# A change to a kernel

A Trainium2 kernel in raw Bass. Each change is traced through the code before it is run; then its result is given, and at the end why.

## The inputs

From the reference program:

~~~python
D_MODEL = 1024
BATCH = 1
SEQ = 256
DEPTH = 2
N_MIXERS = 2
N_CONV_LAYERS = (DEPTH + 1) // 2
N_ATTN_LAYERS = DEPTH // 2
D_FF = 2816
CONV_WIDTH = 3
HEAD_DIM = 64
N_HEADS = D_MODEL // HEAD_DIM
DILATION_GROUPS = ((128, 1), (512, 4), (2048, 16))
N_GROUPS = len(DILATION_GROUPS)
BLOCK = 128
N_BUCKETS = 32
MAX_EXACT = N_BUCKETS // 2
MAX_DISTANCE = 2048
RMS_EPS = 1e-6
NEG_INF = -1e30
DEPTH_2 = 1
RET_HEADS = 4
RET_DK = 128
RET_DV = D_MODEL // RET_HEADS
GDN_HEADS = 4
GDN_DK = 128
GDN_DV = D_MODEL // GDN_HEADS
CHUNK = 64
CONV_K = 4
N_GROUPS_2 = 4
EXPERTS_PER_GROUP = 4
TOP_K = 2
D_FF_EXPERT = 512
ROPE_BASE = 10000.0
NORM_EPS = 1e-6
L2_EPS = 1e-6
N_MOD = 6
RET_QK = RET_HEADS * RET_DK
RET_V = RET_HEADS * RET_DV
GDN_QK = GDN_HEADS * GDN_DK
GDN_V = GDN_HEADS * GDN_DV
IN_WIDTHS = (RET_QK, RET_QK, RET_V, RET_V, GDN_QK, GDN_QK, GDN_V, GDN_V, GDN_HEADS, GDN_HEADS, D_MODEL, D_MODEL)
D_IN = sum(IN_WIDTHS)
F32 = jnp.float32
_drawn_inputs = setup_inputs
def setup_inputs(seed=0):
    out = dict(first_inputs(seed))
    for name, value in second_inputs(seed + 1).items():
        if name != "x":
            out[name + "_2"] = value
    return out
def setup_inputs(seed=0):
    import zlib
    import numpy as np
    out = dict(_drawn_inputs(seed))
    spreads = {}
    factors = {'attn_q_gain': 7.848,
     'attn_k_gain': 7.566,
     'mod_b_2': 4.138,
     'norm_mix_w_2': 8.0,
     'gdn_a_log_2': 4.455,
     'gdn_dt_bias_2': 3.543,
     'gdn_norm_w_2': 8.0,
     'norm_ffn_w_2': 8.0,
     'b_group_2': 8.0,
     'b_router_2': 33.427}
    for name, (base, spread) in spreads.items():
        noise = np.random.default_rng([zlib.crc32(name.encode()), seed]).standard_normal(out[name].shape)
        drawn = base * np.exp(spread * noise) if base else spread * noise
        out[name] = jnp.asarray(drawn.astype(out[name].dtype))
    for name, factor in factors.items():
        out[name] = (out[name] * factor).astype(out[name].dtype)
    return out
~~~

## The kernel

This version passes the check below. Parts that the changes do not touch are left out, as marked.

~~~python
from contextlib import ExitStack
import numpy as np
import concourse.bass as bass
from concourse import mybir
F32 = mybir.dt.float32
F32R = mybir.dt.float32r
ALU = mybir.AluOpType
ACT = mybir.ActivationFunctionType
AX_X = mybir.AxisListType.X
P = 128
T = 256
TT = T // P
D = 1024
KT = D // P
# ... lines 15 to 17 left out
EXPERTS, D_EXP = 16, 512
# ... lines 19 to 31 left out
SPLIT = 3
# ... lines 33 to 36 left out
for _name, _n in (("ffn0", U_FFN), ("conv", U_CONV), ("conv_out", U_OUT), ("ffn1", U_FFN), ("ffn2", U_FFN),
                  ("att", U_ATT), ("att_out", U_OUT), ("ffn3", U_FFN), ("mix", U_MIX), ("mix_out", U_OUT),
                  ("moe", 3 * N_MOE)):
# ... lines 40 to 43 left out
for _name, _n in (("ffn1", 16), ("mix", 16), ("ffn2", 16), ("conv", 24), ("nmix2", 8), ("nffn2", 8), ("c", 8),
                  ("qgain", 3), ("kgain", 3)):
# ... lines 46 to 48 left out
for _name, _n in (("modb", 48), ("taps", 64)):
# ... lines 50 to 62 left out
def build(nc, a, out):
    with ExitStack() as ctx:
# ... lines 65 to 82 left out
        AT, COUNTER = {}, {}
# ... lines 84 to 88 left out
        def S(name):
            name = COUNTER.get(name, name)
            if name not in sems:
                sems[name] = ctx.enter_context(nc.semaphore(name))
            return sems[name]
        def sb(name, shape, dt=F32, scope=ctx):
            return scope.enter_context(nc.sbuf_tensor(name, shape, dt))
# ... lines 96 to 101 left out
        with ExitStack() as sc:
            e_hi = [sb(f"e_hi{i}", [P, 4, P], F32R, sc) for i in range(2)]
            e_lo = [sb(f"e_lo{i}", [P, 4, P], F32R, sc) for i in range(2)]
            hid0_hi, hid0_lo = sb("hid0_hi", [P, 4, T], F32R, sc), sb("hid0_lo", [P, 4, T], F32R, sc)
# ... lines 106 to 108 left out
        ps = ctx.enter_context(nc.psum_tensor("ps", [P, 8, 512], F32))
        GU = [(0, 1), (2, 3)]
        ACC = [4, 5, 6, 7]
        moe_rows = nc.dram_tensor("expert_rows", (2 * T, D), F32, kind="Internal")
# ... lines 113 to 118 left out
            m["prod"] = [sb(f"{tag}_prod{i}", [P, 512], F32, sc) for i in range(2)]
# ... lines 120 to 210 left out
        with ExitStack() as sc:
            xg1_hi, xg1_lo = sb("xg1_hi", [P, KT, T], F32R, sc), sb("xg1_lo", [P, KT, T], F32R, sc)
            with ExitStack() as s2:
                xtok_hi, xtok_lo = sb("xtok_hi", [P, TT, D], F32R, s2), sb("xtok_lo", [P, TT, D], F32R, s2)
# ... lines 215 to 222 stand in the diff
                rw_hi, rw_lo = sb("rw_hi", [P, KT, 20], F32R, s2), sb("rw_lo", [P, KT, 20], F32R, s2)
            ysb_all = sb("ysb", [P, TT, D], F32, sc)
            ysb = [ysb_all[:, i, :] for i in range(2)]
# ... lines 226 to 228 left out
            slot_no = sb("slot_no", [P, T], F32, sc)
            moe_cols = sb("moe_cols", [P, 24], F32, sc)
# ... lines 231 to 235 left out
            key, place = sb("key", [P, 15], F32, sc), sb("place", [P, 15], F32, sc)
            order = sb("order", [P, 15], mybir.dt.int32, sc)
            table, perm = sb("table", [P, 15, 15], F32, sc), sb("perm", [P, 15, 15], F32, sc)
            slot_of, place2, weight2 = (sb(f"by_rank{i}", [P, TT, 15], F32, sc) for i in range(3))
            slot_info = sb("slot_info", [P, TT, 15, 4], F32R, sc)
            winfo, dinfo, weight = (sb(f"by_block{i}", [P, 18], F32, sc) for i in range(3))
            dest = sb("dest", [P, 18], mybir.dt.uint32, sc)
# ... lines 243 to 248 left out
        ident = sb("ident", [P, P])
# ... lines 250 to 281 left out
        def round_ahead(act, first, units=(0, 1)):
# ... lines 283 to 285 left out
        def split_ahead(dve, first, units=(0, 1)):
# ... lines 287 to 289 left out
        def round_unit(act, u, it=None, per=0):
# ... lines 291 to 296 left out
            nc.scalar.activation(hi[u % SPLIT][:, :], raw[raw_slot(u)][:, :], ACT.Copy).then_inc(S("hi_ready"), 1)
        def split_unit(dve, u, it=None, per=0):
# ... lines 299 to 301 left out
            nc.vector.tensor_tensor(lo[u % SPLIT][:, :], raw[raw_slot(u)][:, :], hi[u % SPLIT][:, :].bitcast(F32),
                                    ALU.subtract).then_inc(S("lo_ready"), 1)
# ... lines 304 to 310 left out
        def product(dst, w_hi, w_lo, x_hi, x_lo, start, stop):
            nc.tensor.matmul(dst, w_hi, x_hi, start=start, stop=False, skip_group_check=True)
            nc.tensor.matmul(dst, w_hi, x_lo, start=False, stop=False, skip_group_check=True)
            return nc.tensor.matmul(dst, w_lo, x_hi, start=False, stop=stop, skip_group_check=True)
        def out_unit(pe, u, o_hi, o_lo, k0, first, last, it=None, per=0, between=None):
            pe_wait_unit(pe, u, it, per)
            w_hi = hi[u % SPLIT][:, :].rearrange("p (k n) -> p k n", k=2)
            w_lo = lo[u % SPLIT][:, :].rearrange("p (k n) -> p k n", k=2)
            order = [(k, t) for t in range(TT) for k in range(2)] if last else [(k, t) for k in range(2) for t in range(TT)]
            for step, (k, t) in enumerate(order):
                for n in range(2):
                    if between and (step, n) in between:
                        between[step, n]()
                    ts, ns = slice(t * P, t * P + P), slice(n * 512, n * 512 + 512)
# ... lines 325 to 329 left out
        def tok_unit(pe, u, half, banks, fresh=None, it=None, per=0, between=None):
            pe_wait_unit(pe, u, it, per)
            w_hi = hi[u % SPLIT][:, :].rearrange("p (k n) -> p k n", k=4)
            w_lo = lo[u % SPLIT][:, :].rearrange("p (k n) -> p k n", k=4)
            by_tile = fresh is not None
            for t, k in [(t, k) for t in range(TT) for k in range(4)] if by_tile else [(t, k) for k in range(4) for t in range(TT)]:
                kk, ts = 4 * half + k, slice(t * P, t * P + P)
                if between and (t, k) == (0, 2):
                    between()
                if by_tile and k % 2 == 0:
                    wait_tile_pair(pe, fresh, t, kk // 2)
# ... lines 341 to 350 left out
        def feat_unit(pe, u, bank, turn=None):
            pe_wait_unit(pe, u)
            w_hi = hi[u % SPLIT][:, :].rearrange("p (k n) -> p k n", k=KT)
            w_lo = lo[u % SPLIT][:, :].rearrange("p (k n) -> p k n", k=KT)
# ... lines 355 to 391 left out
        TILE_PARTS = [(half, t) for half in range(2) for t in range(TT)]
# ... lines 393 to 407 left out
        def tiles_act(act, n, gain, next_unit, ahead):
            for i, (half, t) in enumerate(TILE_PARTS):
                ts = slice(t * P, t * P + P)
# ... lines 411 to 421 left out
        def tile_dve(dve, n, half, t, gain):
            i, ts = TILE_PARTS.index((half, t)), slice(t * P, t * P + P)
# ... lines 424 to 449 left out
        def turn_pe(pe, n, src, ready, counts):
            for t in range(TT):
                pe.wait_ge(S(ready), AT.get(ready, 0) + counts[t])
# ... lines 453 to 467 left out
        def turn_dve(dve, n, pairs=range(0, KT, 2)):
            for k in pairs:
# ... lines 470 to 472 left out
                nc.vector.tensor_tensor(xT_lo[:, k:k + 2, :], val[:, k:k + 2, :], xT_hi[:, k:k + 2, :].bitcast(F32),
                                        ALU.subtract).then_inc(S("xT_ready"), 1)
# ... lines 475 to 493 left out
        def ffn_sp(sp, f, w_in, w_out, mod_src=None, mod_ring=None, mod_n=0):
# ... lines 495 to 512 left out
            def step(i, it):
# ... lines 514 to 517 left out
                if f.mod is not None and it is not None:
# ... lines 519 to 522 left out
                    for v in range(2):
                        sp.dma_start(mod_ring[b][:, :, v * 256:v * 256 + 256],
                                     src[:, :, bass.ds(it * 256 + vec[v] * D, 256)]).then_inc(S(f"mod_loaded{b}"), 16)
# ... lines 526 to 555 left out
        def ffn_dve(dve, f, mod_ring=None, mod_part=None, mod_acc=None, mod_n=0, beside_second=None):
            m = f.mem
            def modulation(i, it):
                b = i - f.peel
                dve.wait_ge(S(f"mod_loaded{b}"), it * 32 + (mod_n * 128 + 32))
                for k in range(4):
                    kk = 4 * b + k
# ... lines 563 to 591 left out
                    ins = nc.vector.scalar_tensor_tensor(m["prod"][b][:, c], ps[:, GU[b][t], 256:512], rstd[:, t:t + 1], m["silu"][b][:, c],
                                                         ALU.mult, ALU.mult)
# ... lines 594 to 606 left out
        def ffn_pe(pe, f, then=None, after_first=None):
# ... lines 608 to 623 left out
                        last = nc.tensor.transpose(ps[:, GU[b][0], k * T + t * P:k * T + t * P + P], m["prod"][b][:, c:c + P], ident[:, :])
# ... lines 625 to 1273 left out
        def level_ty_pe(pe, lv):
# ... lines 1275 to 1277 left out
            for t in range(TT):
# ... lines 1279 to 1284 left out
                else:
                    heads(lambda hd, c: nc.tensor.matmul(ps[:, 6 + t, c], ybuf[:, t, hd, :], invT[:, t, hd, :], start=True, stop=True,
                                                         skip_group_check=True)).then_inc(S("gd_ty"), 1)
        INV_DONE = LEVELS - 1
        def gdn_w_pe(pe):
            pe.wait_ge(S("gd_upd1"), INV_DONE)
            pe.wait_ge(S("gd_kg"), 2)
            heads(lambda hd, c: nc.tensor.matmul(ps[:, 4, c], gqk[:, 1, 1, hd, :], invT[:, 1, hd, :], start=True, stop=True,
                                                 skip_group_check=True)).then_inc(S("gd_w"), 1)
        def gdn_u_pe(pe):
# ... lines 1295 to 1297 left out
            for t in range(TT):
                for hd in range(RH):
                    ins = nc.tensor.matmul(wide(4 + 2 * t + hd // 2, hd), invT[:, t, hd, :], gv[:, t, hd, :], start=True, stop=True,
                                           skip_group_check=True)
                ins.then_inc(S("gd_u"), 1)
        def gdn_state_pe(pe):
            pe.wait_ge(S("gd_u_copy0"), AT["gd_u_copy0"] + 2)
            for hd in range(RH):
                ins = nc.tensor.matmul(wide(4 + hd // 2, hd), gqk[:, 0, 1, hd, :], u_sb[0][:, hd, :], start=True, stop=True,
                                       skip_group_check=True)
# ... lines 1308 to 1310 left out
            for hd in range(RH):
                ins = nc.tensor.matmul(wide(6 + hd // 2, hd), dec[:, 0, hd, :], u_sb[0][:, hd, :], start=True, stop=True,
                                       skip_group_check=True)
# ... lines 1314 to 1338 left out
        def ret_scores_pe(pe, hp):
# ... lines 1340 to 1343 left out
            for i in range(2):
                q, k = qrT[:, 0, 2 * hp + i, :], qrT[:, 1, 2 * hp + i, :]
                nc.tensor.matmul(ps[:, 2 + i, 0:T], k[:, 0:P], q, start=True, stop=True, skip_group_check=True)
                nc.tensor.matmul(ps[:, 2 + i, T:T + P], k[:, P:T], q[:, P:T], start=True, stop=True,
                                 skip_group_check=True).then_inc(S(f"ret_score{hp}"), 1)
# ... lines 1349 to 1566 left out
        def merged_hi_act(act, hf):
            if hf:
                wait_used(act, mix_u(N_HALF - 1))
            for b in range(2):
                act.wait_ge(S("mo_turned"), 2 * hf + b + 1)
                nc.scalar.activation(xT_hi[:, 4 * hf + 2 * b:4 * hf + 2 * b + 2, :].rearrange("p k t -> p (k t)"), ps[:, 2 + b, :],
                                     ACT.Copy).then_inc(S("mo_hi"), 1)
        def mix_proj_dve(dve):
# ... lines 1575 to 1591 left out
            for m in range(8):
                split_unit(dve, U0["mix"] + m)
                if m == 3:
                    dve.wait_ge(S("wab_hi"), 1)
                    nc.vector.tensor_tensor(wab_lo[:, :, :], wab[:, :, :], wab_hi[:, :, :].bitcast(F32), ALU.subtract).then_inc(S("wab_lo"), 1)
# ... lines 1597 to 1673 left out
            def then(ins):
                steps[0] += 1
                ins.then_inc(S("gd_small"), 1)
                dve.wait_ge(S("gd_small"), AT["gd_small"] + steps[0])
# ... lines 1678 to 1700 left out
        def gdn_l2_dve(dve):
# ... lines 1702 to 1716 left out
            nc.vector.tensor_tensor(row(GLD, 4), row(GL, 4), row(GC, 4), ALU.subtract).then_inc(S("gd_gld"), 1)
            for t in range(TT):
                dve.wait_ge(S("gd_gb"), AT["gd_gb"] + t + 1)
                for hd in range(RH):
                    i = t * RH + hd
                    nc.vector.tensor_scalar(dec[:, t, hd, :], ps[:, 4 + t, hd * P:hd * P + P], sm[:, GC, i:i + 1], 0.0,
                                            ALU.subtract, ALU.max).then_inc(S("gd_rel"), 1)
# ... lines 1724 to 1782 left out
        def rope_dve(dve, x, c):
# ... lines 1784 to 1795 left out
            nc.vector.tensor_tensor(dst[:, :, :, c, :].rearrange("p t h d -> p (t h) d"),
                                    rtmp[:, 0, :, :, :].rearrange("p t h d -> p (t h) d"),
                                    rtmp[:, 1, :, :, :].rearrange("p t h d -> p (t h) d"),
                                    ALU.add if c else ALU.subtract).then_inc(S("rope_done"), 1)
# ... lines 1800 to 1809 left out
        def gdn_vnew_dve(dve):
            dve.wait_ge(S("gd_u_copy1"), AT["gd_u_copy1"] + 2)
            dve.wait_ge(S("gd_ws"), AT["gd_ws"] + 1)
            for b in range(2):
                nc.vector.tensor_tensor(flat(vnew[:, 2 * b:2 * b + 2, :]), flat(u_sb[1][:, 2 * b:2 * b + 2, :]), ps[:, 4 + b, :],
                                        ALU.subtract).then_inc(S("gd_vnew"), 1)
# ... lines 1816 to 1845 left out
        def merged_lo_dve(dve, hf):
            for b in range(2):
                ks = slice(4 * hf + 2 * b, 4 * hf + 2 * b + 2)
                dve.wait_ge(S("mo_hi"), 2 * hf + b + 1)
                nc.vector.tensor_tensor(xT_lo[:, ks, :].rearrange("p k t -> p (k t)"), ps[:, 2 + b, :],
                                        xT_hi[:, ks, :].rearrange("p k t -> p (k t)").bitcast(F32), ALU.subtract).then_inc(S("mo_lo"), 1)
        DOUBLE = {1: 0, 6: 1, 11: 2}
        N_POS = EXPERTS
        SINGLES = [n for n in range(1, N_POS) if n not in DOUBLE]
        RANK = {n: DOUBLE[n] if n in DOUBLE else len(DOUBLE) + SINGLES.index(n) for n in range(1, N_POS)}
        BLOCKS, GUU, DNU, N_BLOCKS = {}, {}, {}, 0
        for _n in range(N_POS):
            BLOCKS[_n] = (N_BLOCKS, N_BLOCKS + 1) if _n == 0 or _n in DOUBLE else (N_BLOCKS,)
            N_BLOCKS += len(BLOCKS[_n])
        _u = U0["moe"]
        for _n in range(N_POS):
            GUU[_n] = _u
            _u += 4
            if _n >= 2:
                DNU[_n - 1] = (_u, _u + 1)
                _u += 2
# ... lines 1867 to 1886 stand in the diff
            return 2 * (b % 2)
        def y_bank(b):
            return 2 if b in ODD else 4
        Y_ORDER = []
        for _n in range(1, LAST):
            Y_ORDER += sorted(BLOCKS[_n], reverse=True)
        ODD = [BLOCKS[_n][1] for _n in DOUBLE]
        def wait_y_copied(pe, b):
            pe.wait_ge(S("y_copied"), 2 * Y_ORDER.index(b) + 2)
# ... lines 1896 to 1912 left out
        def zero_pool(pool):
# ... lines 1914 to 1916 left out
            for i in range(2 * TT):
                pool.dma_start(moe_rows.ap()[i * P:i * P + P, :], zero[:, :]).then_inc(S("rows_zeroed"), 16)
        def moe_pool(pool):
            pool.wait_ge(S("h_ready"), 28)
            for dst, src in ((strict[:, :], a["strict"]), (slot_no[:, :], a["slot_no"]), (moe_cols[:, :], a["moe_cols"])):
                pool.dma_start(dst, src).then_inc(S("moe_const"), 16)
            pool.dma_start(now[:, :], a["norm_out_w"].rearrange("(o n) -> o n", o=1).to_broadcast([P, D])).then_inc(S("now_loaded"), 16)
# ... lines 1924 to 1941 stand in the diff
            down = a["w_down"].rearrange("o g e (k p) n -> p (o g e) k n", p=P)
            expert = {0: None}
            def pick_expert(src, n, ks):
                if n == 0:
                    return src[:, 0, ks, :]
                return src[:, bass.ds(expert[n], 1), ks, :].rearrange("p e k f -> p (e k) f")
            def load_in(n, i):
                u, ks = GUU[n] + i, slice(2 * i, 2 * i + 2)
# ... lines 1950 to 1971 left out
            for c in range(2):
                for t in range(TT):
                    r = (c * TT + t) * P
                    sp.dma_start(y_back[:, t, c, :], moe_rows.ap()[r:r + P, :]).then_inc(S(f"y_loaded{t}"), 16)
        def router_act(act):
            act.wait_ge(S("router_const"), 80)
            nc.scalar.activation(rw_hi[:, :, :], rw[:, :, :], ACT.Copy).then_inc(S("rw_hi"), 1)
        def moe_act(act):
# ... lines 1980 to 1986 left out
            for t in range(TT):
                act.wait_ge(S("x_turned"), AT["x_turned"] + t + 1)
                for c in range(2):
                    nc.scalar.activation(xtok_hi[:, t, c * 512:c * 512 + 512], ps[:, 4 + 2 * t + c, :], ACT.Copy).then_inc(S("xtok_hi"), 1)
            round_unit(act, GUU[1])
            def gathered(m, f):
                if f % 2 == 0:
                    act.wait_ge(S("fill_hi_mm"), fill_no(m, f))
                    nc.scalar.activation(xg_hi(m)[:, f:f + 2, :].rearrange("p k s -> p (k s)"), ps[:, fill_bank(m, f), :],
                                         ACT.Copy).then_inc(S("fill_hi"), 1)
            def silu(n, *blocks):
                for b in blocks or BLOCKS[n]:
# ... lines 1999 to 2008 stand in the diff
                    act.wait_ge(S("y_odd"), ODD.index(b) + 1)
                else:
                    wait_used(act, DNU[[n for n in BLOCKS if b in BLOCKS[n]][0]][1])
# ... lines 2012 to 2018 stand in the diff
            gathered(0, 6)
            silu(0, 0)
            silu(0, 1)
            round_unit(act, GUU[1] + 1)
            for n in range(1, N_POS):
                for i in range(4):
                    u = GUU[n] + i
                    if n == 1 and i < 2:
                        continue
                    for m, f in FILLED_IN.get(u - 3, ()):
# ... lines 2029 to 2048 left out
                    if n >= 3 and i == 3 and n - 1 in DOUBLE:
                        inner_hi(BLOCKS[n - 1][1])
                if n >= 2:
                    for i in range(2):
                        u = DNU[n - 1][i]
                        for m, f in FILLED_IN.get(u - 3, ()):
                            gathered(m, f)
                        round_unit(act, u)
                        if n == 2 and i == 0:
# ... lines 2058 to 2064 stand in the diff
            inner_hi(BLOCKS[LAST][0])
            round_unit(act, DNU[LAST][1])
            y_copy(BLOCKS[LAST - 1][0])
# ... lines 2068 to 2074 stand in the diff
            nc.vector.tensor_tensor(rw_lo[:, :, :], rw[:, :, :], rw_hi[:, :, :].bitcast(F32), ALU.subtract).then_inc(S("rw_lo"), 1)
        def moe_dve(dve):
            u0 = U0["moe"]
            steps = [0]
            def then(ins):
                steps[0] += 1
                ins.then_inc(S("rt_step"), 1)
                dve.wait_ge(S("rt_step"), steps[0])
# ... lines 2083 to 2092 left out
            nc.vector.tensor_tensor(R2("gx", 4), R2("gl", 4), bc(R("gm", 1), 4), ALU.subtract).then_inc(S("rt_gx"), 1)
# ... lines 2094 to 2103 left out
            nc.vector.tensor_tensor(R2("sx", 4), R2("sm", 4), bc(R("m3", 1), 4), ALU.subtract).then_inc(S("rt_sx"), 1)
# ... lines 2105 to 2126 left out
                then(nc.vector.tensor_scalar(R2("dest", 4)[:, t, :], R2("pr", 4)[:, t, :], moe_cols[:, 16 + t:17 + t], None, ALU.mult))
# ... lines 2128 to 2149 left out
            for t in range(TT):
                permuted(t, 3, slot_of).then_inc(S("slot_ready"), 1)
                dve.wait_ge(S("slot_ready"), AT["slot_ready"] + t + 1)
            split_unit(dve, u0 + 3)
            for t in range(TT):
                for c in range(2):
                    dve.wait_ge(S("xtok_hi"), AT["xtok_hi"] + 2 * t + c + 1)
                    nc.vector.tensor_tensor(xtok_lo[:, t, c * 512:c * 512 + 512], ps[:, 4 + 2 * t + c, :],
                                            xtok_hi[:, t, c * 512:c * 512 + 512].bitcast(F32), ALU.subtract).then_inc(S("xtok_lo"), 1)
# ... lines 2159 to 2162 left out
            def gate_up(n, *blocks):
                for b in blocks or BLOCKS[n]:
                    dve.wait_ge(S("e_silu"), b + 1)
                    if n == 0:
# ... lines 2167 to 2178 stand in the diff
            gathered(0, 3)
            gathered(0, 5)
            gathered(0, 7)
            gate_up(0, 0)
            gate_up(0, 1)
            split_unit(dve, GUU[1] + 1)
            for n in range(1, N_POS):
                for i in range(4):
                    u = GUU[n] + i
                    if n == 1 and i < 2:
                        continue
                    for m, f in FILLED_IN.get(u - 3, ()):
                        gathered(m, f)
                    if n == 2 and i == 2:
                        dve.wait_ge(S("info_mm"), AT["info_mm"] + 1)
                        info = ps[:, 5, 0:4 * N_ROUTED].rearrange("p (b q) -> p b q", q=4)
                        then(nc.vector.tensor_copy(winfo[:, :], info[:, :, 3:4].rearrange("p b q -> p (b q)")))
                        nc.vector.tensor_tensor(weight[:, :], winfo[:, :], info[:, :, 2:3].rearrange("p b q -> p (b q)"),
                                                ALU.add).then_inc(S("weight_ready"), 1)
                        then(nc.vector.tensor_scalar(dinfo[:, :], info[:, :, 1:2].rearrange("p b q -> p (b q)"), 1.0, moe_cols[:, 20:21],
                                                     ALU.subtract, ALU.mult))
                        nc.vector.tensor_tensor(dest[:, :], dinfo[:, :], info[:, :, 0:1].rearrange("p b q -> p (b q)"),
                                                ALU.add).then_inc(S("dest_ready"), 1)
                        gate_up(1)
                    if n >= 3:
                        if i == 0:
                            gate_up(n - 1)
                        if i == 3 and n - 1 >= 2:
                            inner_lo(BLOCKS[n - 1][0])
                        if i == 3 and n not in DOUBLE:
                            for m, f in FILLED_IN.get(u - 2, ()):
                                gathered(m, f)
                    split_unit(dve, u)
                    if n == 1 and i == 2:
# ... lines 2213 to 2220 left out
                        nc.vector.tensor_tensor(slot_info[:, :, :, 3:4].rearrange("p t n o -> p t (n o)"), weight2[:, :, :],
                                                slot_info[:, :, :, 2:3].bitcast(F32).rearrange("p t n o -> p t (n o)"),
                                                ALU.subtract).then_inc(S("info_vals"), 1)
# ... lines 2224 to 2231 left out
                if n >= 2:
                    for i in range(2):
                        u = DNU[n - 1][i]
                        if i or n < 3 or n in DOUBLE:
                            for m, f in FILLED_IN.get(u - 3, ()):
# ... lines 2237 to 2240 left out
            gate_up(LAST)
            split_unit(dve, DNU[0][0])
            split_unit(dve, DNU[LAST][0])
            inner_lo(BLOCKS[LAST][0])
            split_unit(dve, DNU[LAST][1])
# ... lines 2246 to 2252 stand in the diff
                then(nc.vector.tensor_tensor(y_back[:, t, 0, :], y_back[:, t, 0, :], y_back[:, t, 1, :], ALU.add))
                then(nc.vector.tensor_tensor(y_back[:, t, 0, :], y_back[:, t, 0, :], gate_row[:, 1, :], ALU.mult))
                then(nc.vector.tensor_tensor(h[:, t, :], h[:, t, :], y_back[:, t, 0, :], ALU.add))
        def fill_bank(m, f):
            return (4 + f % 4, 7 if f % 2 == 0 else 4, 7)[min(m, 2)]
        def xg_hi(m):
            return (xT_hi, xg1_hi)[(m + 1) % 2]
# ... lines 2260 to 2266 stand in the diff
                wait_pair(pe, n, k)
                for t in range(TT):
                    ts = slice(t * P, t * P + P)
                    last = product(ps[:, 4, t * 20:t * 20 + 20], xT_hi[:, k, ts], xT_lo[:, k, ts], rw_hi[:, k, :], rw_lo[:, k, :],
                                   k == 0 and t == 0, k == KT - 1)
            last.then_inc(S("rt_mm"), 1)
        def rank_pe(pe):
# ... lines 2274 to 2277 left out
            nc.tensor.matmul(ps[:, 4, 0:E], strict[:, :], chosen[0], start=True, stop=True, skip_group_check=True)
            nc.tensor.matmul(ps[:, 4, E:2 * E], strict[:, :], chosen[1], start=True, stop=False, skip_group_check=True)
            nc.tensor.matmul(ps[:, 4, E:2 * E], ones[:, :], chosen[0], start=False, stop=True, skip_group_check=True)
            nc.tensor.matmul(ps[:, 4, 2 * E:3 * E], ones[:, :], chosen[0], start=True, stop=False, skip_group_check=True)
            nc.tensor.matmul(ps[:, 4, 2 * E:3 * E], ones[:, :], chosen[1], start=False, stop=True, skip_group_check=True).then_inc(S("rank_mm"), 1)
        def moe_pe(pe):
            def back_turn(t):
                for k in range(KT):
                    ins = nc.tensor.transpose(ps[:, 4 + 2 * t + k // 4, (k % 4) * P:(k % 4) * P + P], val[:, k, t * P:t * P + P], ident[:, :])
# ... lines 2287 to 2293 stand in the diff
                    i = 8 * m + f
                    pe.wait_ge(S("fill_hi"), (i + 1) // 2)
                    pe.wait_ge(S("fill_lo"), i // 2)
                elif f >= 4:
                    pe.wait_ge(S("fill_lo" if f % 2 else "fill_hi"), f // 2 - 1)
                k0, src = f - f % 2, xtok_lo if f % 2 else xtok_hi
                for k in range(2):
                    for t in range(TT):
                        last = nc.tensor.matmul(ps[:, fill_bank(m, f), k * T:k * T + T], src[:, t, (k0 + k) * P:(k0 + k) * P + P],
                                                pick[:, t, m * T:m * T + T], start=k == 0 and t == 0, stop=t == TT - 1,
                                                skip_group_check=True)
                last.then_inc(S("fill_lo_mm" if f % 2 else "fill_hi_mm"), 1)
            def gate_up_unit(n, i):
                u = GUU[n] + i
                pe_wait_unit(pe, u)
                w_hi, w_lo = (x[u % SPLIT][:, :].rearrange("p (k g f) -> p k g f", k=2, g=2) for x in (hi, lo))
                if n == 0:
                    x_hi, x_lo = xT_hi, xT_lo
                else:
                    m = BATCH_OF[n]
                    x_hi, x_lo = xg_hi(m), xg_lo(m)
# ... lines 2315 to 2317 left out
                fills = list(FILLED_IN.get(u, ()))
                order = [(b, k) for b in BLOCKS[n] for k in range(2)] if i == 3 else [(b, k) for k in range(2) for b in BLOCKS[n]]
                for j, (b, k) in enumerate(order):
                    if i == k == 0:
                        if b >= 2:
# ... lines 2323 to 2331 stand in the diff
                last.then_inc(S("pair_used"), 1)
            def turn(b):
                pe.wait_ge(S("e_prod"), b + 1)
# ... lines 2335 to 2341 stand in the diff
                pe_wait_unit(pe, u)
                w_hi, w_lo = (x[u % SPLIT][:, :].rearrange("p (k n) -> p k n", k=2) for x in (hi, lo))
                blocks = sorted(BLOCKS[n], reverse=True)
                if i == 0:
                    pe.wait_ge(S("e_lo"), BLOCKS[n][-1] + 1)
                    if n >= 2:
                        wait_y_copied(pe, BLOCKS[n - 1][0])
                for b, k in [(b, k) for b in blocks for k in range(2)] if i else [(b, k) for k in range(2) for b in blocks]:
# ... lines 2350 to 2356 stand in the diff
            def first_down_unit(i):
                u = DNU[0][i]
                pe_wait_unit(pe, u)
                w_hi, w_lo = (x[u % SPLIT][:, :].rearrange("p (k n) -> p k n", k=2) for x in (hi, lo))
                for t in range(TT):
                    ts = slice(t * P, t * P + P)
                    for k in range(2):
                        f = 2 * i + k
                        for c in range(2):
                            cs_ = slice(c * 512, c * 512 + 512)
# ... lines 2367 to 2378 stand in the diff
                last.then_inc(S("pair_used"), 1)
            def info():
                pe.wait_ge(S("info_vals"), AT["info_vals"] + 4)
                pe.wait_ge(S("picked"), 2 * (N_POS - 1))
# ... lines 2383 to 2389 stand in the diff
                pe.wait_ge(S("picked"), 2 * N_POS)
# ... lines 2391 to 2397 stand in the diff
            rank_pe(pe)
            gate_up_unit(0, 2)
# ... lines 2400 to 2426 left out
            pe.wait_ge(S("back_ready"), AT["back_ready"] + 1)
# ... lines 2428 to 2433 left out
        def _(sp):
# ... lines 2435 to 2449 left out
            for t in range(TT):
                sp.wait_ge(S("out_ready"), t + 1)
                sp.dma_start(out.rearrange("o (t p) d -> t p (o d)", p=P)[t], ysb[t]).then_inc(S("stored"), 16)
# ... lines 2453 to 2464 left out
        def _(act):
# ... lines 2466 to 2469 left out
            nc.scalar.activation(cs[:, :], cols[:, COL["c"]:COL["c"] + KT], ACT.Silu).then_inc(S("cs_ready"), 1)
# ... lines 2471 to 2546 left out
        def _(pe):
# ... lines 2548 to 2550 left out
            nc.tensor.transpose(ps[:, 2, 0:ROWS_A], rows_a[0:ROWS_A, :], ident[0:ROWS_A, 0:ROWS_A]).then_inc(S("tables_turned"), 1)
            nc.tensor.transpose(ps[:, 3, 0:ROWS_B], rows_b[0:ROWS_B, :], ident[0:ROWS_B, 0:ROWS_B]).then_inc(S("tables_turned"), 1)
# ... lines 2553 to 2573 left out
def constants():
# ... lines 2575 to 2597 left out
    moe_cols = np.concatenate([np.tile(np.arange(EXPERTS), (P, 1)), token, token + P, token + T, token + T + P, -(token + 2 * T),
# ... lines 2599 to 2632 left out
~~~

## The check

Each version is built for the chip and then run in the instruction-level simulator with its race detector on. The run must end, and the outputs must be finite and agree with the reference within bounds. A version can fail by a data race, a semaphore race, a deadlock, NaN or inf, wrong values, a read of memory that it has not written, or a refusal by the build. The simulator fills memory that was never written with NaN and refuses most reads of bytes that still belong to an earlier tile.

## Change 1, to the kernel above

~~~diff
--- before.py
+++ after.py
@@ -215,8 +215,8 @@
             y_back = sb("y_back", [P, TT, 2, D], F32, sc)
             with ExitStack() as s2:
                 last_hi, last_lo = sb("last_hi", [P, D], F32R, s2), sb("last_lo", [P, D], F32R, s2)
-            pick = sb("pick", [P, TT, 18 * P], F32R, sc)
-            pick_last = sb("pick_last", [P, TT, P], F32, sc)
+            pick = sb("pick", [P, TT, 14 * P], F32R, sc)
+            pick_last = sb("pick_last", [P, TT, P // 2], F32, sc)
             back = sb("back", [P, T], F32R, sc)
             prod = [sb(f"prod{i}", [P, 512], F32, sc) for i in range(2)]
             with ExitStack() as s2:
@@ -1867,20 +1867,24 @@
         LAST = N_POS - 1
         DNU[LAST], DNU[0] = (_u + 1, _u + 2), (_u, _u + 3)
         N_ROUTED = N_BLOCKS - 2
-        N_BATCH = N_ROUTED // 2
-        BATCH_OF = {n: (BLOCKS[n][0] - 2) // 2 for n in range(1, N_POS)}
+        SLOTS = {n: P if 2 * T // (RANK[n] + 1) > P // 2 else P // 2 for n in range(1, N_POS)}
+        FIRST_SLOT, N_SLOTS = {}, 0
+        for _n in range(1, N_POS):
+            for _b in BLOCKS[_n]:
+                FIRST_SLOT[_b] = N_SLOTS
+                N_SLOTS += SLOTS[_n]
+        WIDTH = {b: SLOTS[n] for n in range(1, N_POS) for b in BLOCKS[n]}
+        N_BATCH = N_SLOTS // T
+        BATCH_OF = {n: FIRST_SLOT[BLOCKS[n][0]] // T for n in range(1, N_POS)}
+        IN_BATCH = {m: [n for n in BATCH_OF if BATCH_OF[n] == m] for m in range(N_BATCH)}
         FILLED_IN = {}
-        for _n in range(1, N_POS):
-            _m = BATCH_OF[_n] + 1
-            if _m < N_BATCH:
-                for _i in range(4):
-                    _u = GUU[_n] + _i
-                    if _n == 1:
-                        FILLED_IN[_u] = [(_m, _f) for _f in range(3 * _i, min(3 * _i + 3, 8))]
-                    elif len(BLOCKS[_n]) == 2:
-                        FILLED_IN[_u] = [(_m, 2 * _i), (_m, 2 * _i + 1)]
-                    else:
-                        FILLED_IN[_u] = [(_m, 4 * (BLOCKS[_n][0] % 2) + _i)]
+        def rows_of(b):
+            return slice(0, WIDTH.get(b, P))
+        for _m in range(N_BATCH - 1):
+            _units = [GUU[_n] + _i for _n in IN_BATCH[_m] for _i in range(4)]
+            for _f in range(8):
+                _u = _units[_f // 3] if _m == 0 else _units[_f * len(_units) // 8]
+                FILLED_IN.setdefault(_u, []).append((_m + 1, _f))
         def fill_no(m, f):
             return 4 * m + f // 2 + 1
         def gu_bank(b):
@@ -1924,18 +1928,18 @@
             pool.wait_ge(S("moe_const"), 48)
             pool.wait_ge(S("slot_ready"), AT["slot_ready"] + 2)
             for n in range(1, N_POS):
-                b, w = BLOCKS[n][0] - 2, P * len(BLOCKS[n])
+                at, w = FIRST_SLOT[BLOCKS[n][0]], SLOTS[n] * len(BLOCKS[n])
                 for t in range(TT):
                     place = slot_of[:, t, RANK[n]:RANK[n] + 1]
-                    nc.gpsimd.tensor_scalar(pick[:, t, b * P:b * P + w], slot_no[:, 0:w], place, None, ALU.is_equal).then_inc(S("picked"), 1)
-            for t in range(TT):
-                nc.gpsimd.tensor_scalar(pick_last[:, t, :], slot_no[:, 0:P], slot_of[:, t, RANK[LAST]:RANK[LAST] + 1], None,
+                    nc.gpsimd.tensor_scalar(pick[:, t, at:at + w], slot_no[:, 0:w], place, None, ALU.is_equal).then_inc(S("picked"), 1)
+            for t in range(TT):
+                nc.gpsimd.tensor_scalar(pick_last[:, t, :], slot_no[:, 0:SLOTS[LAST]], slot_of[:, t, RANK[LAST]:RANK[LAST] + 1], None,
                                         ALU.is_equal).then_inc(S("picked"), 1)
             pool.wait_ge(S("rows_zeroed"), 64)
             pool.wait_ge(S("dest_ready"), AT["dest_ready"] + 1)
             for i, b in enumerate(Y_ORDER):
                 pool.wait_ge(S("y_copied"), 2 * (i + 1))
-                pool.indirect_dma_start(moe_rows.ap(), bass.IndirectOffsetOnAxis(dest[:, b - 2:b - 1], 0), ysb[i % 2][:, :],
+                pool.indirect_dma_start(moe_rows.ap(), bass.IndirectOffsetOnAxis(dest[rows_of(b), b - 2:b - 1], 0), ysb[i % 2][rows_of(b), :],
                                         None, bounds_check=2 * T - 1, oob_is_err=False).then_inc(S(f"y_stored{i % 2}"), 16)
         def moe_sp(sp):
             gate, up = (a[w].rearrange("o g e (k p) f -> p (o g e) k f", p=P) for w in ("w_gate", "w_up"))
@@ -1999,10 +2003,10 @@
                     wait_used(act, GUU[n] + 3)
                     if b >= 2:
                         act.wait_ge(S("e_turned"), b - 1)
-                    nc.scalar.activation(prod[b % 2][:, :], ps[:, gu_bank(b), :], ACT.Silu).then_inc(S("e_silu"), 1)
+                    nc.scalar.activation(prod[b % 2][rows_of(b), :], ps[rows_of(b), gu_bank(b), :], ACT.Silu).then_inc(S("e_silu"), 1)
             def inner_hi(b):
                 act.wait_ge(S("e_turned"), b + 1)
-                nc.scalar.activation(inner(e_hi, hid0_hi, b), ps[:, 6, :].rearrange("p (k s) -> p k s", k=4), ACT.Copy).then_inc(S("e_hi"), 1)
+                nc.scalar.activation(inner(e_hi, hid0_hi, b), turned_inner(b), ACT.Copy).then_inc(S("e_hi"), 1)
             def y_copy(b):
                 i = Y_ORDER.index(b)
                 if b in ODD:
@@ -2012,7 +2016,7 @@
                 if i >= 2:
                     act.wait_ge(S(f"y_stored{i % 2}"), 16 * (i // 2))
                 for c in range(2):
-                    nc.scalar.activation(ysb[i % 2][:, c * 512:c * 512 + 512], ps[:, y_bank(b) + c, :], ACT.Copy).then_inc(S("y_copied"), 1)
+                    nc.scalar.activation(ysb[i % 2][rows_of(b), c * 512:c * 512 + 512], ps[rows_of(b), y_bank(b) + c, :], ACT.Copy).then_inc(S("y_copied"), 1)
             gathered(0, 0)
             gathered(0, 2)
             gathered(0, 4)
@@ -2058,7 +2062,7 @@
                             inner_hi(3)
                 if n == LAST - 1:
                     act.wait_ge(S("last_turned"), AT["last_turned"] + 1)
-                    nc.scalar.activation(back[:, :], ps[:, 7, 0:T], ACT.Copy).then_inc(S("back_ready"), 1)
+                    nc.scalar.activation(back[rows_of(N_BLOCKS - 1), :], ps[rows_of(N_BLOCKS - 1), 7, 0:T], ACT.Copy).then_inc(S("back_ready"), 1)
             silu(LAST)
             round_unit(act, DNU[0][0])
             round_unit(act, DNU[LAST][0])
@@ -2068,7 +2072,7 @@
             round_unit(act, DNU[0][1])
             wait_used(act, DNU[LAST][1])
             for c in range(2):
-                nc.scalar.activation(last_hi[:, c * 512:c * 512 + 512], ps[:, 4 + c, :], ACT.Copy).then_inc(S("last_hi"), 1)
+                nc.scalar.activation(last_hi[rows_of(N_BLOCKS - 1), c * 512:c * 512 + 512], ps[rows_of(N_BLOCKS - 1), 4 + c, :], ACT.Copy).then_inc(S("last_hi"), 1)
         def router_dve(dve):
             dve.wait_ge(S("router_const"), 80)
             dve.wait_ge(S("rw_hi"), 1)
@@ -2167,12 +2171,13 @@
                         w = by_expert[:, b, 2, 0:1]
                     else:
                         dve.wait_ge(S("weight_ready"), AT["weight_ready"] + 1)
-                        w = weight[:, b - 2:b - 1]
-                    nc.vector.scalar_tensor_tensor(prod[b % 2][:, :], prod[b % 2][:, :], w, ps[:, gu_bank(b) + 1, :], ALU.mult,
+                        w = weight[rows_of(b), b - 2:b - 1]
+                    inp = prod[b % 2][rows_of(b), :]
+                    nc.vector.scalar_tensor_tensor(inp, inp, w, ps[rows_of(b), gu_bank(b) + 1, :], ALU.mult,
                                                    ALU.mult).then_inc(S("e_prod"), 1)
             def inner_lo(b):
                 dve.wait_ge(S("e_hi"), b + 1)
-                nc.vector.tensor_tensor(inner(e_lo, hid0_lo, b), ps[:, 6, :].rearrange("p (k s) -> p k s", k=4),
+                nc.vector.tensor_tensor(inner(e_lo, hid0_lo, b), turned_inner(b),
                                         inner(e_hi, hid0_hi, b).bitcast(F32), ALU.subtract).then_inc(S("e_lo"), 1)
             split_unit(dve, GUU[1])
             gathered(0, 1)
@@ -2246,7 +2251,8 @@
             split_unit(dve, DNU[0][1])
             for c in range(2):
                 dve.wait_ge(S("last_hi"), AT["last_hi"] + c + 1)
-                nc.vector.tensor_tensor(last_lo[:, c * 512:c * 512 + 512], ps[:, 4 + c, :], last_hi[:, c * 512:c * 512 + 512].bitcast(F32),
+                nc.vector.tensor_tensor(last_lo[rows_of(N_BLOCKS - 1), c * 512:c * 512 + 512], ps[rows_of(N_BLOCKS - 1), 4 + c, :],
+                                        last_hi[rows_of(N_BLOCKS - 1), c * 512:c * 512 + 512].bitcast(F32),
                                         ALU.subtract).then_inc(S("last_lo"), 1)
             for t in range(TT):
                 dve.wait_ge(S(f"y_loaded{t}"), 32)
@@ -2260,7 +2266,9 @@
         def xg_lo(m):
             return (xT_lo, xg1_lo)[(m + 1) % 2]
         def inner(ring, first, b):
-            return first[:, :, b * P:b * P + P] if b < 2 else ring[b % 2][:, :, :]
+            return first[:, :, b * P:b * P + P] if b < 2 else ring[b % 2][:, :, rows_of(b)]
+        def turned_inner(b):
+            return ps[:, 6, :].rearrange("p (k s) -> p k s", k=4)[:, :, rows_of(b)]
         def router_pe(pe, n):
             pe.wait_ge(S("rw_lo"), 1)
             for k in range(KT):
@@ -2287,7 +2295,7 @@
                 ins.then_inc(S("x_turned"), 1)
             def fill(m, f):
                 if f == 0:
-                    pe.wait_ge(S("picked"), 2 * max(n for n in BATCH_OF if BATCH_OF[n] == m))
+                    pe.wait_ge(S("picked"), 2 * IN_BATCH[m][-1])
                 if m == 1:
                     pe.wait_ge(S("fill_lo" if f % 2 else "fill_hi"), 4 + f // 2)
                 elif m:
@@ -2323,9 +2331,10 @@
                             pe.wait_ge(S("e_prod"), b - 1)
                         if b - 2 in ODD:
                             wait_y_copied(pe, b - 2)
-                    ss, kk = slice((b % 2) * P, (b % 2) * P + P), 2 * i + k
+                    at, kk = (FIRST_SLOT[b] % T if n else b * P), 2 * i + k
+                    ss = slice(at, at + WIDTH.get(b, P))
                     for g in range(2):
-                        last = product(ps[:, gu_bank(b) + g, :], x_hi[:, kk, ss], x_lo[:, kk, ss], w_hi[:, k, g, :], w_lo[:, k, g, :],
+                        last = product(ps[rows_of(b), gu_bank(b) + g, :], x_hi[:, kk, ss], x_lo[:, kk, ss], w_hi[:, k, g, :], w_lo[:, k, g, :],
                                        kk == 0, kk == KT - 1)
                     if fills and (n == 1 or j in (0, 2)):
                         fill(*fills.pop(0))
@@ -2335,7 +2344,8 @@
                 if b:
                     pe.wait_ge(S("e_lo"), b)
                 for k in range(4):
-                    ins = nc.tensor.transpose(ps[:, 6, k * P:k * P + P], prod[b % 2][:, k * P:k * P + P], ident[:, :])
+                    ins = nc.tensor.transpose(ps[:, 6, k * P:k * P + WIDTH.get(b, P)], prod[b % 2][rows_of(b), k * P:k * P + P],
+                                              ident[rows_of(b), rows_of(b)])
                 ins.then_inc(S("e_turned"), 1)
             def down_unit(n, i):
                 u = DNU[n][i]
@@ -2350,7 +2360,7 @@
                     f, o_hi, o_lo = 2 * i + k, inner(e_hi, hid0_hi, b), inner(e_lo, hid0_lo, b)
                     for c in range(2):
                         cs_ = slice(c * 512, c * 512 + 512)
-                        last = product(ps[:, y_bank(b) + c, :], o_hi[:, f, :], o_lo[:, f, :], w_hi[:, k, cs_], w_lo[:, k, cs_], f == 0, f == 3)
+                        last = product(ps[rows_of(b), y_bank(b) + c, :], o_hi[:, f, :], o_lo[:, f, :], w_hi[:, k, cs_], w_lo[:, k, cs_], f == 0, f == 3)
                     if f == 3 and b in ODD:
                         last.then_inc(S("y_odd"), 1)
                 last.then_inc(S("pair_used"), 1)
@@ -2367,12 +2377,13 @@
                             last = product(ps[:, 2 * t + c, :], hid0_hi[:, f, ts], hid0_lo[:, f, ts], w_hi[:, k, cs_], w_lo[:, k, cs_],
                                            f == 0, False)
                     if i:
+                        rs = rows_of(N_BLOCKS - 1)
                         for c in range(2):
                             cs_ = slice(c * 512, c * 512 + 512)
                             pe.wait_ge(S("last_hi"), AT["last_hi"] + c + 1)
-                            nc.tensor.matmul(ps[:, 2 * t + c, :], back[:, ts], last_hi[:, cs_], start=False, stop=False, skip_group_check=True)
+                            nc.tensor.matmul(ps[:, 2 * t + c, :], back[rs, ts], last_hi[rs, cs_], start=False, stop=False, skip_group_check=True)
                             pe.wait_ge(S("last_lo"), c + 1)
-                            last = nc.tensor.matmul(ps[:, 2 * t + c, :], back[:, ts], last_lo[:, cs_], start=False, stop=True,
+                            last = nc.tensor.matmul(ps[:, 2 * t + c, :], back[rs, ts], last_lo[rs, cs_], start=False, stop=True,
                                                     skip_group_check=True)
                         if t == 0:
                             last.then_inc(S("acc_tile0"), 1)
@@ -2383,7 +2394,8 @@
                 for n in range(1, N_POS):
                     for b in BLOCKS[n]:
                         for t in range(TT):
-                            last = nc.tensor.matmul(ps[:, 5, 4 * (b - 2):4 * (b - 2) + 4], pick[:, t, (b - 2) * P:(b - 1) * P],
+                            last = nc.tensor.matmul(ps[rows_of(b), 5, 4 * (b - 2):4 * (b - 2) + 4],
+                                                    pick[:, t, FIRST_SLOT[b]:FIRST_SLOT[b] + WIDTH[b]],
                                                     slot_info[:, t, RANK[n], :], start=t == 0, stop=t == TT - 1, skip_group_check=True)
                 last.then_inc(S("info_mm"), 1)
             def last_turn():
@@ -2391,7 +2403,7 @@
                 pe.wait_ge(S("fill_hi"), 4 * N_BATCH)
                 pe.wait_ge(S("fill_lo"), 4 * N_BATCH)
                 for t in range(TT):
-                    ins = nc.tensor.transpose(ps[:, 7, t * P:t * P + P], pick_last[:, t, :], ident[:, :])
+                    ins = nc.tensor.transpose(ps[rows_of(N_BLOCKS - 1), 7, t * P:t * P + P], pick_last[:, t, :], ident[:, :])
                 ins.then_inc(S("last_turned"), 1)
             gate_up_unit(0, 0)
             gate_up_unit(0, 1)
~~~

### Trace

1. The diff, hunk by hunk.
- 215: `pick` shrinks to 14·128 columns, `pick_last` to 64.
- 1867: new `SLOTS`, `FIRST_SLOT`, `WIDTH`, `IN_BATCH`, `rows_of`; `N_BATCH`, `BATCH_OF`, `FILLED_IN` rebuilt.
- 1924: pick columns at `FIRST_SLOT`; scatter reads `dest` and `ysb` on `rows_of(b)`.
- 1999, 2012: silu, `inner_hi`, `y_copy` on `rows_of(b)`.
- 2058, 2068: `back`, `last_hi` on the last block's rows.
- 2167, 2246: `gate_up`, `inner_lo`, `last_lo` narrowed.
- 2260: `inner` narrowed; `turned_inner` on bank 6.
- 2287: `picked` wait through `IN_BATCH`.
- 2323, 2335, 2350: gate/up slice, transposes, down products narrowed.
- 2367: `back` matmuls contract over `rs`.
- 2383: `info` writes `ps[rows_of(b), 5, ...]`.
- 2391: `last_turn` writes bank 7 on 64 partitions.

2. Tables. `RANK`: n=1→0, 6→1, 11→2; singles 2,3,4,5,7,8,9,10,12,13,14,15 → 3..14. 512//(r+1) > 64 holds for r ≤ 6 (512//7 = 73, 512//8 = 64). So n = 1,6,11,2,3,4,5 get 128 and n = 7..10, 12..15 get 64. `BLOCKS`: 1:(2,3), 2..5: 4..7, 6:(8,9), 7..10: 10..13, 11:(14,15), 12..15: 16..19. `FIRST_SLOT`: b2 0, b3 128, b4 256, b5 384, b6 512, b7 640, b8 768, b9 896, b10 1024, b11 1088, b12 1152, b13 1216, b14 1280, b15 1408, b16 1536, b17 1600, b18 1664, b19 1728. `N_SLOTS` = 1792 = 14·128, equal to the new `pick` width. `N_BATCH` = 7; `IN_BATCH`: [1], [2,3], [4,5], [6], [7..10], [11], [12..15]. No block crosses a multiple of 256.

3. Capacity. Can a 64-slot block overflow? There are 512 assignments. If rank follows descending count, rank 7 has eight experts at least as full and holds at most 64. The sorting lines (2128 to 2149) are left out. The old double blocks at ranks 1 and 2 fit the same bound (512//4 = 128 for rank 3).

4. `FILLED_IN`. m=0: units GUU[1]+0,1,2 take f 0-2, 3-5, 6-7, as before. m=1, 2: eight units, one fill each, as the old single case. m=3, 5 (doubles): `f*4//8`, two per unit, as before. m=4: sixteen units, `f*16//8` = 0,2,..,14, so n=7 holds f0,f1 at i=0,2, n=8 f2,f3, n=9 f4,f5, n=10 f6,f7. m=6 fills nothing. A single unit has j = 0,1, so its one fill pops at j=0.

5. Do ScalarE and VectorE gather every fill? ScalarE visits u−3 for every gate and down unit of its loop from GUU[1]+2 on; u runs contiguously, so each fill unit is met once. n=8: fills at GUU[8]+0 (f2, even) and +2 (f3, odd). ScalarE gathers f2 before rounding GUU[8]+3. VectorE meets GUU[8]+2 at DNU[7][1]−3 = GUU[8]+5−3, where `i` is 1 and the branch runs. The early gather `u - 2` at i=3 covers GUU[n]+1, which the skipped branch i=0 would cover; unchanged. Totals: `fill_hi` and `fill_lo` reach 4·7 = 28, matching `4 * N_BATCH`.

6. Bank 7 reuse and deadlock. For m ≥ 2, `fill` waits `fill_hi ≥ (i+1)//2` and `fill_lo ≥ i//2`, i = 8m+f. Batch 5, f1 at GUU[7]+2: i=41, needs `fill_hi` 21, the gather of f0 from GUU[7]+0, issued before rounding GUU[7]+3. That gather follows the round of GUU[7]+2 and needs only the fill at GUU[7]+0. f2 at GUU[8]+0: `fill_lo` 21, the gather of f1 at DNU[6][1] = GUU[7]+5, a unit before GUU[8]. Spacing is at least that of the old single case for batch 5, and that of the old double case for batches 4 and 6, so no cycle appears. Batch 6 f0 at GUU[11] follows f7 at GUU[10]+2, gathered at GUU[10]+5. Closed.

7. Is `xg` overwritten while still read? Batch m+1 writes the buffer of batch m−1, whose last gate unit precedes the fill matmul on TensorE, and the gather waits on that matmul. The Trainium skill, PSUM page, states that matmuls start and complete in program order. Is the batch complete before use? Batch 5's f7 is gathered before GUU[11]; the waits at lines 2315 to 2317 are left out. `last_turn` waits 28 on both counters before writing bank 7; the `back` copy stands at n = 14, after batch 6 was gathered around GUU[12]. That order holds.

8. Narrow paths. Silu, `gate_up`, `turn`, `inner_hi/lo`, `down_unit`, `y_copy` and the scatter all use rows 0:64 or columns 0:64 for narrow blocks. The transpose writes `ps[:, 6, kP:kP+64]` from a [64,128] input with a [64,64] identity, and `turned_inner` reads exactly those columns. `pick_last` [128,64] transposes to [64,128]; `back[rs]`, `last_hi[rs]`, `last_lo[rs]` are written on 0:64 and read on 0:64. All operands start at partition 0. Reads match writes here.

9. `info`. Matmuls now write bank 5 columns 4(b−2).. only on partitions 0:64 for b = 10..13 and 16..19, that is columns 32:48 and 56:72. The reader is unchanged: `info = ps[:, 5, 0:4 * N_ROUTED]`, 72 columns on all 128 partitions. Are partitions 64:128 of those columns unwritten? Bank 5 belongs to the one tensor `ps`, and the printed lines write it earlier in full: `back_turn` t=0, k=4..7 fills `ps[:, 5]` columns 0:512, and `fill_bank(0, f)` = 4 + f%4 gives bank 5 for f = 1, 5 over 2·256 columns. So the stale values are finite gathered activations, written under the same name.

10. Are those stale values ordered and harmless? The last writer, fill (0,5), precedes `info` on TensorE, and VectorE waits `info_mm`; VectorE itself already gathered from it. They reach `weight[64:128]` and `dest[64:128]` in the narrow columns. `weight[rows_of(b), ...]` and `dest[rows_of(b), ...]` read only 0:64 there. `dest` is uint32 and takes finite floats in the unused rows; the Trainium skill does not say what the conversion gives, but no printed line reads them.

11. Written bits in `info`. Each block's `start=True` at t=0 clears bits on its quadrants only, t=1 accumulates at once, and data of finished blocks stays. A narrow start touches quadrants 0, 1; the wide b=14 starts afresh on all four. Gate/up and down groups own their banks. Sums are right.

12. Space shrinks: `pick` by 4 KiB, `pick_last` by 512 B per partition. The placement lines are left out. `picked` counts stay 30 and 32; `2 * IN_BATCH[m][-1]` equals the old maximum. Float32r matmuls with 64 output partitions start at partition 0 and stay in one bank.

13. Weighing. No printed line yields a certain fault. The riskiest access is the full-height read of bank 5, closed by the earlier full writes in `fill` and by the `rows_of(b)` reads of `weight` and `dest`. Residual risk lies in the omitted waits for batch readiness, which could race or deadlock under the new batches. The forecast is a pass.

Verdict before the run: it passes the check (chance of passing: 77 in 100).

### Result

The version passed the check. It also gave the right result on a Trainium2 chip.

## Why change 1 passed

A near version read memory that it had not written, or went out of bounds:

~~~text
RuntimeError: Attempt to read data for sbuf tensor by_block2 (id: 137) accessed memory that's potentially conflicting with
  - late (line 95, 
~~~

From that version to this one (the hunks that bear on the fault; one other is left out):

~~~diff
--- before.py
+++ after.py
@@ -1875,5 +1875,4 @@
                 N_SLOTS += SLOTS[_n]
         WIDTH = {b: SLOTS[n] for n in range(1, N_POS) for b in BLOCKS[n]}
-        FULL = sum(WIDTH[b] == P for b in WIDTH)
         N_BATCH = N_SLOTS // T
         BATCH_OF = {n: FIRST_SLOT[BLOCKS[n][0]] // T for n in range(1, N_POS)}
@@ -2172,5 +2171,5 @@
                         w = by_expert[:, b, 2, 0:1]
                     else:
-                        dve.wait_ge(S("weight_ready"), AT["weight_ready"] + 2)
+                        dve.wait_ge(S("weight_ready"), AT["weight_ready"] + 1)
                         w = weight[rows_of(b), b - 2:b - 1]
                     inp = prod[b % 2][rows_of(b), :]
@@ -2198,13 +2197,12 @@
                     if n == 2 and i == 2:
                         dve.wait_ge(S("info_mm"), AT["info_mm"] + 1)
-                        for rs, bs in ((slice(0, P // 2), slice(0, N_ROUTED)), (slice(P // 2, P), slice(0, FULL))):
-                            info = ps[rs, 5, 0:4 * N_ROUTED].rearrange("p (b q) -> p b q", q=4)[:, bs, :]
-                            then(nc.vector.tensor_copy(winfo[rs, bs], info[:, :, 3:4].rearrange("p b q -> p (b q)")))
-                            nc.vector.tensor_tensor(weight[rs, bs], winfo[rs, bs], info[:, :, 2:3].rearrange("p b q -> p (b q)"),
-                                                    ALU.add).then_inc(S("weight_ready"), 1)
-                            then(nc.vector.tensor_scalar(dinfo[rs, bs], info[:, :, 1:2].rearrange("p b q -> p (b q)"), 1.0,
-                                                         moe_cols[rs, 20:21], ALU.subtract, ALU.mult))
-                            nc.vector.tensor_tensor(dest[rs, bs], dinfo[rs, bs], info[:, :, 0:1].rearrange("p b q -> p (b q)"),
-                                                    ALU.add).then_inc(S("dest_ready"), 1)
+                        info = ps[:, 5, 0:4 * N_ROUTED].rearrange("p (b q) -> p b q", q=4)
+                        then(nc.vector.tensor_copy(winfo[:, :], info[:, :, 3:4].rearrange("p b q -> p (b q)")))
+                        nc.vector.tensor_tensor(weight[:, :], winfo[:, :], info[:, :, 2:3].rearrange("p b q -> p (b q)"),
+                                                ALU.add).then_inc(S("weight_ready"), 1)
+                        then(nc.vector.tensor_scalar(dinfo[:, :], info[:, :, 1:2].rearrange("p b q -> p (b q)"), 1.0, moe_cols[:, 20:21],
+                                                     ALU.subtract, ALU.mult))
+                        nc.vector.tensor_tensor(dest[:, :], dinfo[:, :], info[:, :, 0:1].rearrange("p b q -> p (b q)"),
+                                                ALU.add).then_inc(S("dest_ready"), 1)
                         gate_up(1)
                     if n >= 3:
~~~

The weak place is `weight`, the tensor `by_block2`. `gate_up` reads `weight[rows_of(b), b - 2:b - 1]`: all 128 partitions for a wide block, 0:64 for a narrow one. Wide blocks are b = 2..9 and 14, 15, so columns 0..7, 12 and 13; they are not a prefix.

This version writes `weight[:, :]` in full from `ps[:, 5, 0:4 * N_ROUTED]`, so every read is covered. Partitions 64:128 of the narrow columns take old bank 5 data that `back_turn` and `fill` wrote at full height, and `rows_of(b)` keeps readers of `weight` and `dest` off them.

The near version wrote the upper half only for `slice(0, FULL)`. `FULL` counts wide blocks and is 10, so columns 0..9 were written and `weight[64:128]` in columns 12 and 13 never was. The message names `by_block2` against the earlier tile `late` but no instruction; the read is likely the `scalar_tensor_tensor` of `gate_up` for b = 14. The deciding rule comes from the message and the check: the simulator refuses most reads of bytes that still belong to an earlier tile. `dest` had the same gap by the code, which no message shows. On a chip those slots would be scaled by stale bytes (not run).

The trace in hindsight. Steps 9 and 10 decided it: the full-height read of bank 5 meets written data, and `rows_of(b)` avoids the stale rows. The tables of step 2 recount correctly, but the trace never stated that wide columns 12 and 13 need the full write of `weight`, the gap the near version hit.

Step 3 assumed the left-out ranking is by descending count; step 7 rested on left-out batch waits; "The last writer, fill (0,5)" in step 10 rested on the left-out TensorE order. The pass settles the race and deadlock doubt in the simulator; the chip run shows the `dest` conversion of unused rows did no harm there.

To carry over. When some blocks shrink to 64 partitions and others stay at 128, list by index which columns of each per-block table are read at full height and match them to the writer's slices. A count of wide blocks serves as a column bound only if the wide blocks come first.
